# A change to a kernel

A Trainium2 kernel in raw Bass. Each change is traced through the code before it is run; then its result is given, and at the end why.

## The inputs

From the reference program:

~~~python
D_MODEL = 2048
BATCH = 1
SEQ = 512
DEPTH = 1
DEC_BATCH = 8
DEC_SEQ = 4
PAST_LEN = 1024
PAGE_SIZE = 128
N_META = 16
HEAD_DIM = 64
ATTN_WIDTH = D_MODEL // 2
N_HEADS = ATTN_WIDTH // HEAD_DIM
N_KV_HEADS = 2
GROUP = N_HEADS // N_KV_HEADS
KV_WIDTH = N_KV_HEADS * HEAD_DIM
WINDOW = 128
BLOCK = WINDOW
CONV_CH = D_MODEL - ATTN_WIDTH
CONV_WIDTH = 31
MIX_WIDTH = ATTN_WIDTH + CONV_CH
IN_COLS = ATTN_WIDTH + 2 * KV_WIDTH + 2 * CONV_CH
D_FF = 5504
FFN_CONV_WIDTH = 3
LN_EPS = 1e-5
ALPHA = (2 * DEPTH) ** 0.25
BETA = (8 * DEPTH) ** -0.25
kernel_name = 'hymba_conformer_swa_sink_convffn_step'
_drawn_inputs = setup_inputs
def setup_inputs(seed: int = 0) -> dict:
    key = jax.random.key(seed)
    ks = jax.random.split(key, 24)
    def nrm(k, shape, scale):
        return jax.random.normal(k, shape, jnp.float32) * scale
    return {
        'x_prompt': nrm(ks[0], (BATCH, SEQ, D_MODEL), 1.0),
        'x_sample': nrm(ks[1], (DEC_BATCH, DEC_SEQ, D_MODEL), 1.0),
        'state_attn_k': nrm(ks[2], (DEPTH, DEC_BATCH, WINDOW, N_KV_HEADS, HEAD_DIM), 1.0),
        'state_attn_v': nrm(ks[3], (DEPTH, DEC_BATCH, WINDOW, N_KV_HEADS, HEAD_DIM), 1.0),
        'state_conv': nrm(ks[4], (DEPTH, DEC_BATCH, CONV_WIDTH - 1, CONV_CH), 0.5),
        'state_ffn_conv': nrm(ks[5], (DEPTH, DEC_BATCH, FFN_CONV_WIDTH - 1, 2 * D_FF), 1.0),
        'meta_tokens': nrm(ks[6], (N_META, D_MODEL), 1.0),
        'w_in': nrm(ks[7], (DEPTH, D_MODEL, IN_COLS), D_MODEL ** -0.5),
        'b_in': nrm(ks[8], (DEPTH, IN_COLS), 0.02),
        'attn_sinks': nrm(ks[9], (DEPTH, N_HEADS), 1.0),
        'conv_w': nrm(ks[10], (DEPTH, CONV_WIDTH, CONV_CH), CONV_WIDTH ** -0.5),
        'conv_b': nrm(ks[11], (DEPTH, CONV_CH), 0.02),
        'conv_ln_g': 1.0 + nrm(ks[12], (DEPTH, CONV_CH), 0.02),
        'conv_ln_b': nrm(ks[13], (DEPTH, CONV_CH), 0.02),
        'w_out': nrm(ks[14], (DEPTH, MIX_WIDTH, D_MODEL), MIX_WIDTH ** -0.5 * BETA),
        'b_out': nrm(ks[15], (DEPTH, D_MODEL), 0.02),
        'ln1_g': 1.0 + nrm(ks[16], (DEPTH, D_MODEL), 0.02),
        'ln1_b': nrm(ks[17], (DEPTH, D_MODEL), 0.02),
        'ffn_w_up': nrm(ks[18], (DEPTH, D_MODEL, 2 * D_FF), D_MODEL ** -0.5),
        'ffn_conv_w': nrm(ks[19], (DEPTH, FFN_CONV_WIDTH, 2 * D_FF), FFN_CONV_WIDTH ** -0.5),
        'ffn_conv_b': nrm(ks[20], (DEPTH, 2 * D_FF), 0.02),
        'ffn_w_down': nrm(ks[21], (DEPTH, D_FF, D_MODEL), D_FF ** -0.5 * BETA),
        'ln2_g': 1.0 + nrm(ks[22], (DEPTH, D_MODEL), 0.02),
        'ln2_b': nrm(ks[23], (DEPTH, D_MODEL), 0.02),
    }
def setup_inputs(seed=0):
    import zlib
    import numpy as np
    out = dict(_drawn_inputs(seed))
    spreads = {}
    factors = {'b_in': 2.712,
     'attn_sinks': 8.0,
     'conv_b': 6.563,
     'conv_ln_g': 8.0,
     'conv_ln_b': 8.0,
     'b_out': 3.197,
     'ln1_g': 2.787,
     'ln1_b': 2.713,
     'ffn_conv_b': 6.999,
     'ln2_g': 2.828,
     'ln2_b': 2.878}
    for name, (base, spread) in spreads.items():
        noise = np.random.default_rng([zlib.crc32(name.encode()), seed]).standard_normal(out[name].shape)
        drawn = base * np.exp(spread * noise) if base else spread * noise
        out[name] = __import__('jax').numpy.asarray(drawn.astype(out[name].dtype))
    for name, factor in factors.items():
        out[name] = (out[name] * factor).astype(out[name].dtype)
    return out
~~~

## The kernel

This version passes the check below. Parts that the changes do not touch are left out, as marked.

~~~python
from contextlib import ExitStack, contextmanager
import numpy as np
import concourse.bass as bass
from concourse import mybir
F32 = mybir.dt.float32
F32R = mybir.dt.float32r
BF16 = mybir.dt.bfloat16
ALU = mybir.AluOpType
ACT = mybir.ActivationFunctionType
AX = mybir.AxisListType
P = 128
D_MODEL = 2048
SEQ, N_META = 512, 16
# ... lines 14 to 16 left out
TOK = N_PROMPT + N_SAMPLE
HALF = TOK // 2
REST = N_PROMPT - HALF
FTAPS = 3
D0 = N_META
U0 = D0 - (FTAPS - 1)
W0 = U0 - U0 % 4
# ... lines 24 to 27 left out
W_TOK, D_TOK = TOK - W0, TOK - D0
# ... lines 29 to 38 left out
FT = D_FF // P
# ... lines 40 to 43 left out
X_PART = 2
# ... lines 45 to 51 left out
OUT_A = OUT0 + KT
UP0 = OUT_A + 2 * KT
N_PROD = 7
N_UP = N_PROD * FT
SLOTS = 3
HT = W_TOK // 2
# ... lines 58 to 69 left out
HD = (D0 + TOK) // 2 - D0
BANK_OF = (4, 5, 6, 5, 4, 5, 6)
# ... lines 72 to 78 stand in the diff
ALL_COMB = KT + 5 * GROUPS
T_AT = {2: 1, 3: 2, 1: 3, 5: 4}
# ... lines 81 to 95 left out
H_COLS = H_PROMPT + DEC_B * H_SEQ
H_OUT = H_COLS - (FTAPS - 1)
H_FIRST = W0 + HT - U0
H_MID = N_PROMPT - (W0 + HT)
KEYS_S = WINDOW + N_SAMPLE
XS = 4 * KEYS_S
# ... lines 102 to 104 left out
QUARTER = D_TOK // 4
Q_MEAN, Q_SQUARE, RSTD_BANK = 4, 6, 2
C_QUARTER = W_TOK // 4
# ... lines 108 to 125 left out
def build(nc, dram):
    ctx = ExitStack()
    with ctx:
        base = (nc.sbuf_base + 63) // 64 * 64
        big = KT * TOK * 4
        def at(name, shape, dtype, offset):
            assert offset % 32 == 0 and offset + int(np.prod(shape[1:])) * 4 // (2 if dtype == BF16 else 1) \
                <= nc.sbuf_usable_end - base, name
            return nc.alloc_sbuf_tensor_at(name, shape, dtype, offset=base + offset)
# ... lines 135 to 143 left out
        r1, r2 = 0, 2 * big
# ... lines 145 to 156 left out
        early = Region(r2 + big // 2, r2 + big)
# ... lines 158 to 184 left out
        left = Region(keep.at, nc.sbuf_usable_end - base)
# ... lines 186 to 196 left out
        w_hi3 = at("w_hi3", [P, 1024], F32R, r2 + big)
        w_lo3 = at("w_lo3", [P, 1024], F32R, r2 + big + 4096)
        xn = at("xn", [P, 2, TOK], F32, left.at)
        down_start = left.at
# ... lines 201 to 212 stand in the diff
        d_s3 = [down_at("d_s3", [P, PAIRS * P]), None]
        first_raw = [at(f"first_raw{i}", [P, F_TILES * P], F32, down_at.at + i * F_TILES * P * 4) for i in range(3)]
# ... lines 215 to 221 left out
        ln = Region(4 * big, comb_end)
        ln_shift1 = ln("ln_shift1", [P, TOK])
# ... lines 224 to 229 stand in the diff
        sq2 = at("sq2", [P, 2, TOK], F32, spare_slots(1))
        ln_rstd2 = at("ln_rstd2", [P, TOK], F32, spare_slots(2, 1))
        ln_mu2 = at("ln_mu2", [P, TOK], F32, spare_slots(2, 2))
        ln_sum2 = at("ln_sum2", [P, TOK], F32, spare_slots(3))
        f_hi = at("f_hi", [P, 8, 2 * HT], F32R, big + POS[0] * 64 * HT)[:, PAIRS:, :]
        f_lo = at("f_lo", [P, 8, 2 * HT], F32R, big + POS[1] * 64 * HT)[:, PAIRS:, :]
        f_raw = at("f_raw", [P, 8, 2 * HT], F32, big + POS[1] * 64 * HT)[:, PAIRS:, :]
# ... lines 237 to 240 left out
        ff = Region(r1, big)
        raw_a22 = ff("raw_a22", [P, 1024])
        u_two = ff("u_two", [P, HT])
        u_three = ff("u_three", [P, HT])
        assert ff.at <= 4 * TOK * 4
        raw_a12 = ff("raw_a12", [P, 1024])
        hbuf = ff("hbuf", [P, 2, H_COLS])
# ... lines 248 to 252 left out
        acc = ctx.enter_context(nc.psum_tensor("acc", [P, 4, 2, 512], F32))
# ... lines 254 to 269 left out
        def bank(b, c0=0, c1=HT):
            return acc[:, b // 2, b % 2, c0:c1]
        def whi(n):
            return w_hi[:, n % SLOTS, :] if n % SLOTS < 2 else w_hi2[:, :]
        def wlo(n):
            return w_lo[:, n % SLOTS, :] if n % SLOTS < 2 else w_lo2[:, :]
# ... lines 276 to 299 left out
        first_half, second_half = slice(W0, W0 + HT), slice(W0 + HT, TOK)
# ... lines 301 to 303 left out
        def out_hi(i):
            return w_hi[:, i % 3, :] if i % 3 < 2 else w_hi3[:, :]
        def out_lo(i):
            return w_lo[:, i % 3, :] if i % 3 < 2 else w_lo3[:, :]
# ... lines 308 to 314 stand in the diff
        def group_rows(g, t, h):
# ... lines 316 to 320 left out
        def twice(b):
            return bank(b).unsqueeze(1).broadcast_to([P, 2, HT])
        def prod_comb(j, k, b):
            return comb[:, POS[j], k, b, :]
        def sem(name):
            return ctx.enter_context(nc.semaphore(name))
        x_loaded = [sem(f"x_loaded{i}") for i in range(KT // X_PART)]
# ... lines 328 to 333 left out
        hi_ready, lo_ready, half_used = sem("hi_ready"), sem("lo_ready"), sem("half_used")
# ... lines 335 to 346 left out
        a11_in, s1_in, s3_in, a12_in, a22_in = sem("a11_in"), sem("s1_in"), sem("s3_in"), sem("a12_in"), sem("a22_in")
        s1_summed, s3_summed, s2_made, s4_made, s2_loaded, s2_first, s4_first = sem("s1_summed"), sem("s3_summed"), sem("s2_made"), sem("s4_made"), sem("s2_loaded"), sem("s2_first"), sem("s4_first")
        up_hi, up_lo, up_used = sem("up_hi"), sem("up_lo"), sem("up_used")
        x1_ready, x1_early, x1_spilled, comb_hi, comb_ready, t_made = sem("x1_ready"), sem("x1_early"), sem("x1_spilled"), sem("comb_hi"), sem("comb_ready"), sem("t_made")
        p1_copied, u2_made, u3_made = sem("p1_copied"), sem("u2_made"), sem("u3_made")
        c11_made, c12_made, c21_made, c22_made = sem("c11_made"), sem("c12_made"), sem("c21_made"), sem("c22_made")
# ... lines 353 to 371 left out
        def _(sp):
# ... lines 373 to 406 left out
            def quarter(f, q):
                return dram["w_up"][bass.ds(f * 4 + q, 1)].rearrange("a p c -> (a p) c")
            def load_a11(f):
                sp.dma_start(raw_a11[:, :], quarter(f, 0)).then_inc(a11_in, 16)
            def load_s1(f):
                sp.dma_start(sum_1[:, :], quarter(f, 2)).then_inc(s1_in, 16)
            def load_s3(f):
                sp.dma_start(sum_3[:, :], quarter(f, 0)).then_inc(s3_in, 16)
            def load_a12(f):
                sp.dma_start(raw_a12[:, :], quarter(f, 1)).then_inc(a12_in, 16)
            def load_a22(f):
                sp.dma_start(raw_a22[:, :], quarter(f, 3)).then_inc(a22_in, 16)
# ... lines 419 to 421 left out
            def up_loads(f, p):
                sp.wait_ge(s2_made, f)
                sp.wait_ge(up_lo, nth(f, 0))
                load_a11(f + 1)
                sp.wait_ge(up_lo, nth(f, 2))
                load_s1(f + 1)
                sp.wait_ge(up_lo, nth(f, 3))
                load_s3(f + 1)
                sp.wait_ge(up_lo, nth(f, 4))
                sp.wait_ge(s4_made, f)
                load_a12(f + 1)
                spill(f - 1, p)
                sp.wait_ge(up_lo, nth(f, 5))
                load_a22(f + 1)
            for i in range(N_PASS):
                if i == 2:
                    sp.wait_ge(ln_out, CT)
                if i == KT + 4:
                    sp.wait_ge(attn_out, KT)
# ... lines 441 to 452 stand in the diff
            sp.wait_ge(t_made, 8)
# ... lines 454 to 456 left out
            sp.wait_ge(up_lo, nth(0, 2))
# ... lines 458 to 460 left out
            sp.wait_ge(up_lo, nth(0, 3))
            load_s3(1)
            sp.wait_ge(x1_spilled, 64)
            sp.wait_ge(t_made, 16)
# ... lines 465 to 474 stand in the diff
            def load_pair(p):
# ... lines 476 to 486 left out
            def load_d_a11(b):
                sp.dma_start(d_a11[:, :], quarter_down(b, 0)).then_inc(a11_in, 16)
# ... lines 489 to 498 left out
            sp.wait_ge(up_lo, last + 3)
            load_d_a11(0)
            load_d_s1(0)
            sp.wait_ge(up_lo, last + 4)
# ... lines 503 to 567 left out
        def _(pe):
            def half(n, slot, a, rhs_hi, rhs_lo, cut, k0=0, nk=8, first=True, last=True, ready=None):
                pe.wait_ge(lo_ready, n + 1)
                for k in range(nk):
# ... lines 572 to 575 left out
                    for q, (wt, x) in enumerate(terms):
                        for h, (c0, c1) in enumerate(cut):
                            mm = pe.matmul(acc[:, a, h, 0:c1 - c0], wt[:, slot, w], x[:, t, c0:c1],
                                           start=first and k == 0 and q == 0, stop=last and k == nk - 1 and q == 2)
                mm.then_inc(half_used, 1)
            def row_tile(n, slot, a, k, t, rhs_hi, rhs_lo, cut, start, stop):
                w = slice(k * P, (k + 1) * P)
                for q, (wt, x) in enumerate([(w_hi, rhs_hi), (w_hi, rhs_lo), (w_lo, rhs_hi)]):
                    for h, (c0, c1) in enumerate(cut):
                        mm = pe.matmul(acc[:, a, h, 0:c1 - c0], wt[:, slot, w], x[:, t, c0:c1],
                                       start=start and q == 0, stop=stop and q == 2)
                return mm
            def pair(n, accs, rhs_hi, rhs_lo, cut, k0, order, ready, nk=8, first=True, last=True):
                done = [0, 0]
                for slot in order:
# ... lines 591 to 595 left out
                    mm = row_tile(n, slot, accs[slot], k, k0 + k, rhs_hi, rhs_lo, cut, first and k == 0, last and k == nk - 1)
# ... lines 597 to 606 left out
            def stat(a, which, src, cut):
                for h, (c0, c1) in enumerate(cut):
                    mm = pe.matmul(acc[:, a, h, 0:c1 - c0], ones[:, which, :], src[:, c0:c1], start=True, stop=True)
# ... lines 610 to 620 left out
            def scores(j, first):
# ... lines 622 to 626 left out
                for pair in range(2):
                    for r in (2 * pair, 2 * pair + 1):
                        for kv in range(N_KV):
                            o, c = slice(kv * HEAD, (kv + 1) * HEAD), (r % 2) * 256
                            mm = pe.matmul(S(2 * kv + pair)[:, c:c + 256], q_s[o, N_META + P * r:N_META + P * (r + 1)],
                                           kT[o, P * r:P * r + 256], start=True, stop=True)
                    mm.then_inc(scores_ready, 1)
            def turn(j):
                for i, b in enumerate(BANKS):
                    pe.wait_ge(probs_ready, j * 4 + i + 1)
                    for c in range(4):
                        mm = pe.transpose(S(b)[:, c * P:(c + 1) * P], probs[:, b, c * P:(c + 1) * P], ident[:, :])
                    mm.then_inc(turned, 1)
            def weigh(j):
                for n, b in enumerate(BANKS):
                    pe.wait_ge(turned_out, j * 4 + n + 1)
                    o = slice(b // 2 * HEAD, (b // 2 + 1) * HEAD)
                    for i in range(2):
                        r = b % 2 * 2 + i
                        for t in range(2):
                            mm = pe.matmul(S(0)[o, r * P:(r + 1) * P], v_tok[:, r + t, o],
# ... lines 648 to 672 left out
            def small_parts(k):
# ... lines 674 to 678 left out
                for kv in range(N_KV):
# ... lines 680 to 689 left out
                    mm = pe.matmul(acc[:, 0, kv, 2 * KEYS_S:2 * KEYS_S + N_META], q_meta[o, :, :].rearrange("p j t -> p (j t)"),
# ... lines 691 to 709 left out
            for kv in range(N_KV):
                mm = pe.transpose(acc[0:N_META, 1, 0, kv * P:(kv + 1) * P], xs[:, XS + kv * N_META:XS + (kv + 1) * N_META], ident[:, :])
# ... lines 712 to 715 left out
            for kv in range(N_KV):
# ... lines 717 to 725 left out
                mm = pe.matmul(out[o, 2 * P:3 * P], v_small[0:N_META, 1, o], small_meta[0:N_META, kv, :], start=True, stop=True)
# ... lines 727 to 729 left out
            def out_conv(i):
# ... lines 731 to 736 left out
                for k in range(8):
# ... lines 738 to 742 left out
                    for q, (wt, x) in enumerate(((out_hi(i), conv_hi), (out_hi(i), conv_lo), (out_lo(i), conv_hi))):
                        mm = pe.matmul(bank(4 + m % 4), wt[:, w], x[:, k, half_cols[h]], start=k == 0 and q == 0, stop=k == 7 and q == 2)
# ... lines 745 to 758 left out
            def quarters(b, src, which, first, count):
                for g in range(4):
                    t0 = first + g * count
                    mm = pe.matmul(acc[32 * g:32 * g + 32, b // 2, b % 2, 0:count], ones[:, which, 0:32], src[:, t0:t0 + count],
# ... lines 763 to 774 left out
            quarters(C_MEAN, ln_sum, 0, W0, C_QUARTER).then_inc(stat_mm, 1)
            pe.wait_ge(conv_sq_added, CT)
            quarters(C_SQUARE, conv_sq, 0, W0, C_QUARTER).then_inc(stat_mm, 1)
# ... lines 778 to 782 left out
            for g in range(4):
                mm = pe.matmul(acc[:, 3, g // 2, (g % 2) * C_QUARTER:(g % 2 + 1) * C_QUARTER],
                               ident[:, 32 * g:32 * g + 1].broadcast_to([P, P]), c_rstd, start=True, stop=True)
            mm.then_inc(stat_mm, 1)
# ... lines 787 to 792 left out
            for i in range(N_OUT):
# ... lines 794 to 800 left out
            def stat_term(a, src, cut, start, stop):
# ... lines 802 to 837 stand in the diff
                up_product(f, 5, n + 5, made[3])
                pe.wait_ge(c22_made, f + 1)
# ... lines 840 to 855 stand in the diff
                    pe.wait_ge(f_out, d - 3)
                elif d == 0:
                    pe.wait_ge(c11_made, FT)
# ... lines 859 to 861 left out
            def first_tile(d):
                n = N_UP + d
                pe.wait_ge(up_lo, n + 1)
                pe.wait_ge(f_lo_made, F_TILES)
                first_free(d)
                for t in range(F_TILES):
                    for q, (wt, x) in enumerate(((whi(n), f_hi), (whi(n), f_lo), (wlo(n), f_hi))):
                        for h in range(2):
                            mm = pe.matmul(acc[:, (d + 2) % 4, h, 0:HD], wt[:, t * P:(t + 1) * P], x[:, t, h * HD:(h + 1) * HD],
                                           start=t == 0 and q == 0, stop=t == F_TILES - 1 and q == 2)
                mm.then_inc(up_used, 1)
# ... lines 873 to 888 left out
            def down_product(b, s):
# ... lines 890 to 895 left out
                for e in range(PAIRS):
                    p = PAIRS * c + e
                    for q, (wt, lo) in enumerate(((whi(n), 0), (whi(n), 1), (wlo(n), 0))):
                        mm = pe.matmul(bank(a, 0, HD), wt[:, e * P:(e + 1) * P], item(j, p, lo),
# ... lines 900 to 917 left out
            for g in range(4):
                mm = pe.matmul(bank(RSTD_BANK + g, 0, QUARTER), ones[32 * g:32 * g + 1, 2, :], q_rstd[32 * g:32 * g + 1, :],
# ... lines 920 to 922 left out
        def _(act):
# ... lines 924 to 1084 left out
            def row_mean(h):
                act.wait_ge(row_stat, 2 * h + 1)
                act.activation(ln_mu[:, half_cols[h]], bank(2 * h), ACT.Copy).then_inc(row_mu, 1)
# ... lines 1088 to 1093 left out
            def comb_top(j, k, src):
                act.activation(prod_comb(j, k, 0), src, ACT.Copy).then_inc(comb_hi, 1)
# ... lines 1096 to 1103 left out
            for m in range(KT):
# ... lines 1105 to 1112 left out
                if m == 4:
                    conv_dev()
# ... lines 1115 to 1122 stand in the diff
                    row_square(i - 2)
                if i == KT + 2:
# ... lines 1125 to 1127 left out
            for i in range(2):
                row_square(N_OUT - 2 + i)
                if N_OUT + i - KT - 6 in ROWS_AT:
                    first_rows(ROWS_AT.index(N_OUT + i - KT - 6))
# ... lines 1132 to 1134 left out
                    act.wait_ge(sq_summed, max(1, q - 2))
                act.activation(sq2[:, q % 2, D0:], resid[:, last_row(q), D0:], ACT.Square).then_inc(squared, 1)
# ... lines 1137 to 1143 stand in the diff
            def hi_s2(f, n):
                if isinstance(f, int) and f == 0:
# ... lines 1146 to 1155 left out
            def hi_a12(f, n):
                act.wait_ge(a12_in, f * 16)
                up_hi_of(n, raw_a12)
# ... lines 1159 to 1169 left out
            act.wait_ge(half_used, UP0)
            act.wait_ge(up_used, 1)
            act.activation(p_one[:, :], bank(4), ACT.Copy).then_inc(p1_copied, 1)
            hi_s2(0, 1)
            def second_rows(g):
                act.wait_ge(row_scaled, KT + 2 * g + 2)
# ... lines 1176 to 1181 stand in the diff
                act.wait_ge(t_made, 4 * g + T_AT[j])
# ... lines 1183 to 1208 stand in the diff
                if not (isinstance(f, int) and f == 0):
                    act.wait_ge(prod_done, f)
                act.activation(tbuf[:, a, :], hbuf[:, a, 0:H_OUT], ACT.Identity, scale=pcol("ffn_w", f * 6 + 3 * a),
# ... lines 1212 to 1216 left out
            def tap0_gate(f):
                act.wait_ge(c11_made, f + 1)
# ... lines 1219 to 1222 left out
                act.activation(tbuf[:, 0, :], tbuf[:, 0, :], ACT.Silu).then_inc(silu_done, 1)
            def up_first(f, n):
# ... lines 1225 to 1258 stand in the diff
                act.activation(whi(n)[:, 0:src.shape[-1]], src, ACT.Copy).then_inc(up_hi, 1)
            def first_top(d):
                act.wait_ge(up_used, N_UP + d - 2)
                act.wait_ge(out_in[d % 3], (len(range(d % 3, N_PASS, 3)) + d // 3 + 1) * 16)
                weight_top(N_UP + d, first_raw[d % 3][:, :])
            def down_top(b, s):
                n = DOWN0 + N_PROD * b + s
                act.wait_ge(up_used, n - 2)
                if s == 0:
                    act.wait_ge(a11_in, 16 * (FT + b))
# ... lines 1269 to 1314 left out
            def early_top(p, k):
                if k in (5, 6, 7):
                    raw_top((0, 4, 6)[k - 5], p)
                elif 1 <= k <= 4:
                    sum_item_top((2, 3, 1, 5)[k - 1], p)
# ... lines 1320 to 1407 left out
        def _(dve):
# ... lines 1409 to 1592 left out
            def cut_lo(which, k, split):
                dve.wait_ge(cut_hi, LN_BASE[which] + k + 1)
                dst, hi = split
# ... lines 1596 to 1604 left out
            def residual(ct):
# ... lines 1606 to 1609 left out
                if ct < N_PLAIN:
                    dve.wait_ge(half_used, OUT0 + ct + 1)
# ... lines 1612 to 1622 left out
                dve.wait_ge(half_used, OUT0 + ct + 1)
                dve.scalar_tensor_tensor(out=halves(r), in0=AW(a), scalar=pcol("b_out", ct), in1=halves(x), op0=ALU.add,
                                         op1=ALU.add).then_inc(attn_out, 1)
            def row_shift(ct):
                r = resid[:, ct, W0:]
                dve.wait_ge(attn_out, ct + 1)
                if ct:
                    dve.scalar_tensor_tensor(out=r, in0=r, scalar=pcol("b_out", ct), in1=ln_shift1[:, W0:], op0=ALU.add,
                                             op1=ALU.subtract).then_inc(row_shifted, 1)
                else:
                    dve.tensor_tensor(r, r, ln_shift1[:, W0:], ALU.subtract).then_inc(row_shifted, 1)
            def prep_out(i):
# ... lines 1635 to 1642 stand in the diff
                if m < N_PLAIN:
                    dve.wait_ge(row_shifted, m + 1)
                else:
                    dve.wait_ge(attn_out, m + 1)
                dve.tensor_tensor(r, r, bank(4 + m % 4), ALU.add).then_inc(row_added, 1)
            def row_variance(h):
# ... lines 1649 to 1651 left out
                st.did(dve.tensor_tensor(ln_sum[:, t], bank(2 * h), ln_mu[:, t], ALU.mult))
                st.wait()
                st.did(dve.tensor_tensor(ln_rstd1[:, t], bank(2 * h + 1), ln_sum[:, t], ALU.subtract))
                st.wait()
                dve.tensor_scalar(ln_rstd1[:, t], ln_rstd1[:, t], 0.0, LN_EPS, ALU.max, ALU.add).then_inc(row_var, 1)
            def row_inverse(h):
                t = half_cols[h]
                dve.wait_ge(row_std, h + 1)
                dve.reciprocal(bank(2 * h + 1), ln_rstd1[:, t]).then_inc(row_rstd, 1)
            def first_scale(k):
                dve.wait_ge(row_rstd, 2)
                rows = [resid[:, k + 8 * t, first_half] for t in range(2)]
                for r in rows:
                    dve.tensor_tensor(r, r, bank(0), ALU.subtract).then_inc(row_off, 1)
                for t, r in enumerate(rows):
                    dve.wait_ge(row_off, 2 * k + t + 1)
                    dve.tensor_tensor(r, r, bank(1), ALU.mult).then_inc(row_scaled, 1)
            def comb_low(j, k, src, count):
                dve.wait_ge(comb_hi, count)
                dve.tensor_tensor(prod_comb(j, k, 1), src, prod_comb(j, k, 0).bitcast(F32), ALU.subtract).then_inc(comb_ready, 1)
# ... lines 1672 to 1691 left out
                    cut_lo(0, m - LN_AT - 1, (conv_lo, conv_hi))
            for i in range(N_OUT):
# ... lines 1694 to 1699 stand in the diff
                    row_inverse(0)
                if i - KT - 5 in ROWS_AT:
                    first_scale(ROWS_AT.index(i - KT - 5))
                if i - KT - 7 in ROWS_AT:
                    first_low(ROWS_AT.index(i - KT - 7))
            row_add(N_OUT - 1)
            for k in range(8):
                if ROWS_AT[k] + KT + 7 >= N_OUT:
                    first_low(k)
            def up_lo_of(n, src):
                dve.tensor_tensor(wlo(n), src[:, :], whi(n).bitcast(F32), ALU.subtract).then_inc(up_lo, 1)
            def low(f, j, n, src):
                dve.wait_ge(up_hi, nth(f, j))
                up_lo_of(n + j, src)
# ... lines 1714 to 1720 stand in the diff
                dve.wait_ge(up_lo, nth(f, 1))
                dve.tensor_tensor(sum_2[:, :], sum_2[:, :], raw_a12[:, :], ALU.add).then_inc(s4_made, 1)
            dve.wait_ge(row_added, 2 * KT)
            row_variance(1)
            def centre(g):
                for t in range(2):
                    r = group_rows(g, t, 1)
                    dve.tensor_tensor(r, r, twice(2), ALU.subtract).then_inc(row_off, 1)
            def stretch(g):
                dve.wait_ge(row_rstd, 3)
                for t in range(2):
                    r = group_rows(g, t, 1)
                    dve.wait_ge(row_off, KT + 2 * g + t + 1)
                    dve.tensor_tensor(r, r, twice(3), ALU.mult).then_inc(row_scaled, 1)
# ... lines 1735 to 1740 stand in the diff
                dve.wait_ge(t_made, 4 * g + T_AT[2])
                dve.scalar_tensor_tensor(out=t_of[1], in0=t_of[2], scalar=-1.0, in1=b22, op0=ALU.mult, op1=ALU.subtract).then_inc(t_made, 1)
                dve.wait_ge(t_made, 4 * g + T_AT[1])
                dve.scalar_tensor_tensor(out=t_of[5], in0=t_of[1], scalar=-1.0, in1=b21, op0=ALU.mult, op1=ALU.subtract).then_inc(t_made, 1)
            def lows_of(j, g):
                dve.wait_ge(t_made, 4 * g + 4)
                src = group_rows(g, 1, 1) if j == 6 else group_sum(j, g)
                dve.wait_ge(comb_hi, KT + (1, 2, 3, 5, 6).index(j) * GROUPS + g + 1)
                dve.tensor_tensor(group_comb(j, g, 1), src, group_comb(j, g, 0).bitcast(F32), ALU.subtract).then_inc(comb_ready, 1)
# ... lines 1750 to 1764 left out
            low(0, 2, 0, sum_1)
# ... lines 1766 to 1768 left out
            def seqs(ap):
                return ap.rearrange("p (s t) -> p s t", s=DEC_B)
# ... lines 1771 to 1777 stand in the diff
                    dve.wait_ge(taps_done[0], f)
                prompt, sample = second(0)
                dve.tensor_tensor(prompt, bank(6, 0, H_MID), u_two[:, 0:H_MID], ALU.add)
                dve.tensor_tensor(sample, seqs(bank(6, H_MID)), seqs(u_two[:, H_MID:]), ALU.add).then_inc(c12_made, 1)
            def c22(f):
                dve.wait_ge(u3_made, f + 1)
                if not (isinstance(f, int) and f == 0):
                    dve.wait_ge(saved[1], f)
                    dve.wait_ge(taps_done[1], f)
                prompt, sample = second(1)
                dve.scalar_tensor_tensor(out=prompt, in0=bank(6, 0, H_MID), scalar=-1.0, in1=u_three[:, 0:H_MID], op0=ALU.mult, op1=ALU.subtract)
# ... lines 1789 to 1804 stand in the diff
                    if k == 2:
                        dve.wait_ge(tap1_done[a], f + 1)
                    dve.scalar_tensor_tensor(out=tbuf[:, a, :], in0=hbuf[:, a, k:k + H_OUT], scalar=pcol("ffn_w", f * 6 + (3 * a + k)),
                                             in1=tbuf[:, a, :], op0=ALU.mult, op1=ALU.add).then_inc(tap1_done[a] if k == 1 else taps_done[a], 1)
            def gated(f, p):
                dve.wait_ge(silu_done, f + 1)
                dve.wait_ge(taps_done[1], f + 1)
                if not (isinstance(f, int) and f < 3):
                    dve.wait_ge(act_spilled, f * 16 - 32)
                dve.tensor_tensor(prod_f[:, p, 0:SEQ], tbuf[:, 0, 0:SEQ], tbuf[:, 1, 0:SEQ], ALU.mult)
                v = [bass.AP(tensor=tbuf, offset=a * H_OUT + H_PROMPT, ap=[[2 * H_OUT, P], [H_SEQ, DEC_B], [1, DEC_T]]) for a in range(2)]
                dve.tensor_tensor(seqs(prod_f[:, p, SEQ:D_TOK]), v[0], v[1], ALU.mult).then_inc(prod_done, 1)
            def up_block(f, n, p, last=False):
                c12(f - 1)
                low(f, 2, n, sum_1)
                taps(f - 1, 1)
# ... lines 1821 to 1827 stand in the diff
                u3(f)
                c22(f)
                low(f, 6, n, sum_2)
                if not last:
                    low(f + 1, 0, n + 7, raw_a11)
                    make_s2(f + 1)
                    c21(f)
                    low(f + 1, 1, n + 7, sum_2)
            for g in range(GROUPS):
                lows_of(2, g)
            low(0, 3, 0, sum_3)
# ... lines 1839 to 1842 left out
            low(0, 5, 0, raw_a22)
# ... lines 1844 to 1846 left out
            dve.wait_ge(x1_spilled, 64)
            c22(0)
# ... lines 1849 to 1855 stand in the diff
            up_block(1, N_PROD, 0)
            up_block(2, 2 * N_PROD, 1)
            up_block(3, 3 * N_PROD, 2)
            with dve.Fori(0, (FT - 7) // 3) as i:
                for b in range(3):
                    up_block(i * 3 + (4 + b), N_PROD * (4 + b), b)
            for f in range(FT - 3, FT - 1):
                up_block(f, N_PROD * f, (f - 1) % 3)
            def weight_low(n, src):
                dve.wait_ge(up_hi, n + 1)
                cols = src.shape[-1]
                dve.tensor_tensor(wlo(n)[:, 0:cols], src, whi(n)[:, 0:cols].bitcast(F32), ALU.subtract).then_inc(up_lo, 1)
            def first_act_low(a):
                dve.wait_ge(f_hi_made, a + 1)
                dve.tensor_tensor(f_lo[:, a, 0:D_TOK], f_raw[:, a, 0:D_TOK], f_hi[:, a, 0:D_TOK].bitcast(F32), ALU.subtract).then_inc(f_lo_made, 1)
# ... lines 1871 to 1879 left out
            def make_d_s2(b):
                dve.wait_ge(s1_sums[b % 2], nth_sum(b))
                dve.wait_ge(a11_in, 16 * (FT + b))
# ... lines 1883 to 2173 left out
            def quarter(f, q):
                return dram["w_up"][bass.ds(f * 4 + q, 1)].rearrange("a p c -> (a p) c")
# ... lines 2176 to 2194 left out
            def up_block(f):
                save(f - 1, 0, c12_made)
                history(f, 1)
                sum_s1(f + 1)
                history(f, 0)
                sum_s3(f + 1)
                save(f, 1, c22_made)
# ... lines 2202 to 2357 left out
~~~

## The check

Each version is built for the chip and then run in the instruction-level simulator with its race detector on. The run must end, and the outputs must be finite and agree with the reference within bounds. A version can fail by a data race, a semaphore race, a deadlock, NaN or inf, wrong values, a read of memory that it has not written, or a refusal by the build. The simulator fills memory that was never written with NaN and refuses most reads of bytes that still belong to an earlier tile. The race detector takes semaphore waits and drains, with what follows from them, as order. Queue order serves between TensorE's matmuls and transposes, except in the row-tile case below; on another engine it does not order a compute instruction's write after an earlier compute instruction's read, whatever the distance. It also counts as data races, when nothing orders them, two engines on one PSUM bank and 32-partition quadrant, reads included; two matmuls from different row tiles of one tiling mode into one bank and quadrant; and two Pool instructions in which different Q7 cores both read or both write the same 16 partitions, the cores being counted from each operand's start partition. A wait on an engine's compute instruction covers its earlier compute instructions. Most reads of SBUF or PSUM bytes last written under another tensor's name are refused, padding included.

## Change 1, to the kernel above

~~~diff
--- before.py
+++ after.py
@@ -72,7 +72,9 @@
 POS = (0, 2, 3, 4, 1, 5, 6)
 N_OUT = 2 * KT
 N_PASS = N_OUT + 2
-ORDER0 = (1, 3, 4, 5, 2, 6, 7)
+MADE = ((3, 5, 6, 7, 4, 8, 9), (1, 10, 11, 12, 2, 13, 14))
+USED = ((1, 5, 6, 7, 3, 8, 9), (2, 10, 11, 12, 4, 13, 14))
+EARLY_AT = (10, 13)
 SUMMED = KT - 4
 ROWS_AT = (0, 1, 3, 4, 5, 7, 8, 10)
 GROUPS = 4
@@ -201,12 +203,14 @@
         raw_a11 = left("raw_a11", [P, 1024])
         sum_1 = left("sum_1", [P, 1024])
         sum_3 = left("sum_3", [P, 1024])
+        spare_at = left.at
         left("spare", [P, SPARE, TOK])
         ln_mu = at("ln_mu", [P, TOK], F32, left.at - 2 * TOK * 4)
         ln_rs = at("ln_rs", [P, TOK], F32, left.at - 3 * TOK * 4)
         tb = at("tb", [P, 2, TOK], F32, left.at - TOK * 4)
         sum_2 = left("sum_2", [P, 1024])
         p_one = left("p_one", [P, HT])
+        p_one1 = at("p_one1", [P, HT], F32, spare_at + 2 * TOK * 4)
         down_at = Region(down_start, left.at)
         d_a11 = down_at("d_a11", [P, PAIRS * P])
         d_s1 = [down_at("d_s1", [P, PAIRS * P]), None]
@@ -224,6 +228,9 @@
         ln.at = 4 * big + 3328
         ln_sq1 = ln("ln_sq1", [P, 2, TOK])
         ln_rstd1 = ln("ln_rstd1", [P, TOK])
+        early_hi = [at("early_hi0", [P, 1024], F32R, r2 + 4 * TOK * 4), at("early_hi1", [P, 1024], F32R, r2 + big + 8192)]
+        early_lo = [ln("early_lo0", [P, 1024], F32R), at("early_lo1", [P, 1024], F32R, r2 + big + 12288)]
+        early_a12 = at("early_a12", [P, 1024], F32, r2 + big + 12288)
         def spare_slots(r, n=0):
             return big + (r * 8 + 4) * 8 * HT + n * D_TOK * 4 - D0 * 4
         ln_sq2 = at("ln_sq2", [P, 2, TOK], F32, spare_slots(0))
@@ -308,7 +315,15 @@
         def out_raw(i):
             return stage[:, i % 3, :] if i % 3 < 2 else sum_3[:, :]
         def nth(f, j):
-            return f * N_PROD + j + 1 if not (isinstance(f, int) and f == 0) else ORDER0[j]
+            return f * N_PROD + j + 1 if not (isinstance(f, int) and f < 2) else MADE[f][j]
+        def nth_used(f, j):
+            return f * N_PROD + j + 1 if not (isinstance(f, int) and f < 2) else USED[f][j]
+        def block_one(f):
+            return isinstance(f, int) and f == 1
+        def first_product(f):
+            return p_one1[:, :] if block_one(f) else p_one[:, :]
+        def c11_bank(f):
+            return 7 if block_one(f) else 4
         def row_and_square(m, h):
             square = 2 * KT + m % 4
             return resid[:, m:square + 1:square - m, half_cols[h]]
@@ -441,12 +456,15 @@
                     sp.dma_start(sum_2[:, :], dram["w_up"][2]).then_inc(s2_loaded, 16)
                     load_s1(0)
                 load_out(i)
-            sp.wait_ge(up_lo, 1)
+                if i == 3:
+                    sp.wait_ge(half_used, OUT_A)
+                    load_a11(1)
+                    sp.dma_start(early_a12[:, :], quarter(1, 1)).then_inc(x_loaded[0], 16)
+            sp.wait_ge(up_lo, nth(0, 0))
             load_s3(0)
             def spill_rows(k, done):
                 sp.wait_ge(x1_ready, KT + 4 * (k // 2) + 4)
                 sp.dma_start(dram["x1_spill"][:, k::8, :], resid[:, k:KT:8, D0:]).then_inc(done, 16)
-            load_a11(1)
             for k in range(4):
                 spill_rows(k, x1_early)
             sp.wait_ge(x1_early, 64)
@@ -465,10 +483,11 @@
             load_a12(1)
             sp.wait_ge(up_lo, nth(0, 5))
             load_a22(1)
+            up_loads(1, 0)
             with sp.Fori(0, (FT - 4) // 3) as i:
                 for b in range(3):
-                    up_loads(i * 3 + (1 + b), b)
-            for f in range(FT - 3, FT - 1):
+                    up_loads(i * 3 + (2 + b), (1 + b) % 3)
+            for f in range(FT - 2, FT - 1):
                 up_loads(f, (f - 1) % 3)
             def load_first(d):
                 sp.dma_start(first_raw[d % 3][:, :], dram["w_first"][M_FIRST[d]]).then_inc(out_in[d % 3], 16)
@@ -802,36 +821,37 @@
                 for h, (c0, c1) in enumerate(cut):
                     mm = pe.matmul(acc[:, a, h, 0:c1 - c0], ones[:, 1, :], src[:, c0:c1], start=start, stop=stop)
                 return mm
-            def up_row(hi, lo, j, k, start, stop):
-                for q, (wt, b) in enumerate(((hi, 0), (hi, 1), (lo, 0))):
-                    mm = pe.matmul(bank(BANK_OF[j]), wt[:, k * P:(k + 1) * P], prod_comb(j, k, b), start=start and q == 0,
+            def up_row(hi, lo, b, j, k, start, stop):
+                for q, (wt, c) in enumerate(((hi, 0), (hi, 1), (lo, 0))):
+                    mm = pe.matmul(bank(b), wt[:, k * P:(k + 1) * P], prod_comb(j, k, c), start=start and q == 0,
                                    stop=stop and q == 2, skip_group_check=True)
                 return mm
-            def early_product(i, j):
-                pe.wait_ge(up_lo, ORDER0[j])
+            def early_product(f, j, hi, lo):
+                pe.wait_ge(up_lo, nth(f, j))
                 for k in range(8):
-                    mm = up_row(out_hi(i), out_lo(i), j, k, j == 0 and k == 0, k == 7)
+                    mm = up_row(hi, lo, c11_bank(f), j, k, j == 0 and k == 0, k == 7)
                 mm.then_inc(up_used, 1)
             def up_product(f, j, n, made=None):
                 pe.wait_ge(up_lo, nth(f, j))
                 for k in range(8):
                     if made is not None and k % 2 == 0:
                         pe.wait_ge(comb_ready, made + k // 2 + 1)
-                    mm = up_row(whi(n), wlo(n), j, k, j < 3 and k == 0, k == 7)
+                    mm = up_row(whi(n), wlo(n), BANK_OF[j], j, k, j < 3 and k == 0, k == 7)
                 mm.then_inc(up_used, 1)
             def up_block(f, n):
-                pe.wait_ge(c11_made, f)
-                up_product(f, 0, n)
+                if not block_one(f):
+                    pe.wait_ge(c11_made, f)
+                    up_product(f, 0, n)
                 pe.wait_ge(c21_made, f)
                 up_product(f, 1, n + 1)
                 pe.wait_ge(c12_made, f)
                 up_product(f, 2, n + 2)
-                up_rest(f, n)
-            def up_rest(f, n, first=False):
+                up_rest(f, n, early=block_one(f))
+            def up_rest(f, n, first=False, early=False):
                 made = [KT + p * GROUPS if first else None for p in range(5)]
                 pe.wait_ge(u2_made, f + 1)
                 up_product(f, 3, n + 3, made[2])
-                if not first:
+                if not early:
                     pe.wait_ge(p1_copied, f + 1)
                     up_product(f, 4, n + 4)
                 pe.wait_ge(u3_made, f + 1)
@@ -840,16 +860,20 @@
                 up_product(f, 6, n + 6, made[4])
             pe.wait_ge(row_added, 2 * KT)
             pe.wait_ge(comb_ready, KT)
-            early_product(N_OUT, 0)
+            early_product(0, 0, out_hi(N_OUT), out_lo(N_OUT))
+            early_product(1, 0, early_hi[0], early_lo[0])
             pe.wait_ge(p1_copied, 1)
-            early_product(N_OUT + 1, 4)
+            early_product(0, 4, out_hi(N_OUT + 1), out_lo(N_OUT + 1))
+            pe.wait_ge(p1_copied, 2)
+            early_product(1, 4, early_hi[1], early_lo[1])
             for j in (1, 2):
                 up_product(0, j, j, KT + (j - 1) * GROUPS)
-            up_rest(0, 0, first=True)
+            up_rest(0, 0, first=True, early=True)
+            up_block(1, N_PROD)
             with pe.Fori(0, (FT - 4) // 3) as i:
                 for b in range(3):
-                    up_block(i * 3 + (1 + b), N_PROD * (1 + b))
-            for f in range(FT - 3, FT):
+                    up_block(i * 3 + (2 + b), N_PROD * (2 + b))
+            for f in range(FT - 2, FT):
                 up_block(f, N_PROD * f)
             def first_free(d):
                 if d >= 4:
@@ -1115,8 +1139,16 @@
                     shift_out(1, 0, halves(ln_shift1[:, toks(1)]))
                 if LN_AT <= m < LN_AT + CT:
                     ln_tile(0, m - LN_AT, ACT.Silu, "cln_g", "cln_b", conv_hi)
+            def early_top(k):
+                if k:
+                    act.wait_ge(x_loaded[0], 32)
+                else:
+                    act.wait_ge(a11_in, 16)
+                act.activation(early_hi[k][:, :], (raw_a11, early_a12)[k][:, :], ACT.Copy).then_inc(up_hi, 1)
             for i in range(N_OUT):
                 prep_out(i + 2)
+                if i in EARLY_AT:
+                    early_top(EARLY_AT.index(i))
                 if i - KT - 6 in ROWS_AT:
                     first_rows(ROWS_AT.index(i - KT - 6))
                 if i >= 2:
@@ -1137,7 +1169,7 @@
             def up_hi_of(n, src):
                 act.activation(whi(n), src[:, :], ACT.Copy).then_inc(up_hi, 1)
             def slot_free(f, j):
-                act.wait_ge(up_used, f * N_PROD + (j - 2))
+                act.wait_ge(up_used, f * N_PROD + (j - 2) if not (isinstance(f, int) and f < 2) else nth_used(f, j - 3))
             def hi_a11(f, n):
                 act.wait_ge(a11_in, f * 16)
                 up_hi_of(n, raw_a11)
@@ -1176,6 +1208,9 @@
                 for t in range(2):
                     for k in (2 * g, 2 * g + 1):
                         x1_tile(1, k + 8 * t)
+                if g == 1:
+                    act.wait_ge(up_used, nth_used(1, 0))
+                    act.activation(first_product(1), bank(c11_bank(1)), ACT.Copy).then_inc(p1_copied, 1)
             def group_top(j, g, src):
                 act.activation(group_comb(j, g, 0), src, ACT.Copy).then_inc(comb_hi, 1)
             def sum_top(j, g):
@@ -1183,26 +1218,26 @@
                 group_top(j, g, group_sum(j, g))
             second_rows(0)
             second_rows(1)
-            act.wait_ge(up_lo, 2)
+            act.wait_ge(up_lo, nth(0, 4))
             hi_s1(0, 2)
             sum_top(1, 0)
             second_rows(2)
             sum_top(1, 1)
             second_rows(3)
             sum_top(1, 2)
-            act.wait_ge(up_used, 2)
+            act.wait_ge(up_used, nth_used(0, 4))
             hi_s3(0, 3)
             sum_top(1, 3)
             for j in (2, 3, 5):
                 for g in range(GROUPS):
                     sum_top(j, g)
                 if j == 3:
-                    act.wait_ge(up_used, ORDER0[2])
+                    act.wait_ge(up_used, nth_used(0, 2))
                     hi_a22(0, 5)
             for g in range(GROUPS):
                 act.wait_ge(x1_ready, KT + 4 * g + 4)
                 group_top(6, g, group_rows(g, 1, 1))
-            act.wait_ge(up_used, ORDER0[3])
+            act.wait_ge(up_used, nth_used(0, 3))
             hi_s4(0, 6)
             def tap0(f, a):
                 act.wait_ge(hist_in[a], f + 1)
@@ -1225,34 +1260,41 @@
                 slot_free(f, 2)
                 hi_s1(f, n + 2)
                 tap0_up(f - 1)
-                act.wait_ge(up_used, f * N_PROD + 1)
-                act.activation(p_one[:, :], bank(4), ACT.Copy).then_inc(p1_copied, 1)
+                if not block_one(f):
+                    act.wait_ge(up_used, f * N_PROD + 1)
+                    act.activation(p_one[:, :], bank(4), ACT.Copy).then_inc(p1_copied, 1)
                 hi_s3(f, n + 3)
                 tap0_gate(f - 1)
-                slot_free(f, 4)
-                hi_a12(f, n + 4)
+                if not block_one(f):
+                    slot_free(f, 4)
+                    hi_a12(f, n + 4)
                 silu(f - 1)
                 slot_free(f, 5)
                 hi_a22(f, n + 5)
                 slot_free(f, 6)
                 hi_s4(f, n + 6)
-                act.wait_ge(up_used, f * N_PROD + 5)
+                act.wait_ge(up_used, nth_used(f, 4))
                 act.wait_ge(taps_done[0], f)
-                act.activation(hbuf[:, 0, 0:H_FIRST], bank(4, U0 - W0), ACT.Copy).then_inc(c11_made, 1)
+                act.activation(hbuf[:, 0, 0:H_FIRST], bank(c11_bank(f), U0 - W0), ACT.Copy).then_inc(c11_made, 1)
             def up_next(f, n):
-                hi_a11(f + 1, n + 7)
-                slot_free(f, 8)
+                if not (isinstance(f, int) and f == 0):
+                    hi_a11(f + 1, n + 7)
+                    slot_free(f, 8)
+                else:
+                    act.wait_ge(up_used, nth_used(0, 5))
                 hi_s2(f + 1, n + 8)
             act.wait_ge(x1_early, 64)
             act.wait_ge(x1_spilled, 64)
             act.wait_ge(comb_ready, ALL_COMB)
             act.activation(hbuf[:, 0, 0:H_FIRST], bank(4, U0 - W0), ACT.Copy).then_inc(c11_made, 1)
             up_next(0, 0)
+            up_first(1, N_PROD)
+            up_next(1, N_PROD)
             with act.Fori(0, (FT - 4) // 3) as i:
                 for b in range(3):
-                    up_first(i * 3 + (1 + b), N_PROD * (1 + b))
-                    up_next(i * 3 + (1 + b), N_PROD * (1 + b))
-            for f in range(FT - 3, FT - 1):
+                    up_first(i * 3 + (2 + b), N_PROD * (2 + b))
+                    up_next(i * 3 + (2 + b), N_PROD * (2 + b))
+            for f in range(FT - 2, FT - 1):
                 up_first(f, N_PROD * f)
                 up_next(f, N_PROD * f)
             def weight_top(n, src):
@@ -1635,8 +1677,12 @@
                 if i < N_OUT:
                     dve.wait_ge(hi_ready, OUT_A + i + 1)
                 else:
-                    dve.wait_ge(up_hi, i - N_OUT + 1)
+                    dve.wait_ge(up_hi, i - N_OUT + 3)
                 dve.tensor_tensor(out_lo(i), out_raw(i), out_hi(i).bitcast(F32), ALU.subtract).then_inc(lo_ready if i < N_OUT else up_lo, 1)
+            def early_low(k):
+                dve.wait_ge(up_hi, k + 1)
+                dve.tensor_tensor(early_lo[k][:, :], (raw_a11, early_a12)[k][:, :], early_hi[k][:, :].bitcast(F32),
+                                  ALU.subtract).then_inc(up_lo, 1)
             def row_add(i):
                 m, r = i % KT, resid[:, i % KT, half_cols[i // KT]]
                 dve.wait_ge(half_used, OUT_A + i + 1)
@@ -1694,6 +1740,8 @@
                 if i >= 1:
                     row_add(i - 1)
                 prep_out(i + 2)
+                if i - 1 in EARLY_AT:
+                    early_low(EARLY_AT.index(i - 1))
                 if i == KT + 3:
                     row_variance(0)
                 if i == KT + 4:
@@ -1714,7 +1762,7 @@
             def make_s2(f):
                 dve.wait_ge(s1_summed, f * 16 + 16)
                 dve.wait_ge(a11_in, f * 16)
-                dve.wait_ge(up_lo, f * N_PROD)
+                dve.wait_ge(up_lo, nth(f - 1, 6))
                 dve.tensor_tensor(sum_2[:, :], sum_1[:, :], raw_a11[:, :], ALU.add).then_inc(s2_made, 1)
             def make_s4(f):
                 dve.wait_ge(a12_in, f * 16)
@@ -1735,6 +1783,8 @@
             def sums_of(g):
                 b11, b12, b21, b22 = group_rows(g, 0, 0), group_rows(g, 0, 1), group_rows(g, 1, 0), group_rows(g, 1, 1)
                 t_of = {j: group_sum(j, g) for j in (1, 2, 3, 5)}
+                if g == 2:
+                    dve.wait_ge(up_used, nth_used(1, 4))
                 dve.wait_ge(x1_ready, KT + 4 * g + 4)
                 dve.tensor_tensor(t_of[2], b11, b12, ALU.subtract).then_inc(t_made, 1)
                 dve.tensor_tensor(t_of[3], b22, b12, ALU.subtract).then_inc(t_made, 1)
@@ -1771,7 +1821,7 @@
             def second(a):
                 return hbuf[:, a, H_FIRST:H_PROMPT], seqs(hbuf[:, a, H_PROMPT:H_COLS])[:, :, 2:H_SEQ]
             def c12(f):
-                dve.wait_ge(up_used, f * N_PROD + 7)
+                dve.wait_ge(up_used, nth_used(f, 6))
                 dve.wait_ge(u2_made, f + 1)
                 if not (isinstance(f, int) and f == 0):
                     dve.wait_ge(saved[0], f)
@@ -1789,16 +1839,16 @@
                 dve.scalar_tensor_tensor(out=sample, in0=seqs(bank(6, H_MID)), scalar=-1.0, in1=seqs(u_three[:, H_MID:]), op0=ALU.mult,
                                          op1=ALU.subtract).then_inc(c22_made, 1)
             def c21(f):
-                dve.wait_ge(up_used, f * N_PROD + 6)
-                dve.scalar_tensor_tensor(out=hbuf[:, 1, 0:H_FIRST], in0=bank(5, U0 - W0), scalar=-1.0, in1=p_one[:, U0 - W0:], op0=ALU.mult,
+                dve.wait_ge(up_used, nth_used(f, 5))
+                dve.scalar_tensor_tensor(out=hbuf[:, 1, 0:H_FIRST], in0=bank(5, U0 - W0), scalar=-1.0, in1=first_product(f)[:, U0 - W0:], op0=ALU.mult,
                                          op1=ALU.subtract).then_inc(c21_made, 1)
             def u2(f):
-                dve.wait_ge(up_used, nth(f, 1))
+                dve.wait_ge(up_used, nth_used(f, 1))
                 dve.wait_ge(p1_copied, f + 1)
-                dve.tensor_tensor(u_two[:, :], bank(5), p_one[:, :], ALU.add).then_inc(u2_made, 1)
+                dve.tensor_tensor(u_two[:, :], bank(5), first_product(f), ALU.add).then_inc(u2_made, 1)
             def u3(f):
-                dve.wait_ge(up_used, nth(f, 3))
-                dve.tensor_tensor(u_three[:, :], bank(5), p_one[:, :], ALU.add).then_inc(u3_made, 1)
+                dve.wait_ge(up_used, nth_used(f, 3))
+                dve.tensor_tensor(u_three[:, :], bank(5), first_product(f), ALU.add).then_inc(u3_made, 1)
             def taps(f, a):
                 dve.wait_ge(tap0_done[a], f + 1)
                 for k in (1, 2):
@@ -1821,7 +1871,8 @@
                 low(f, 3, n, sum_3)
                 taps(f - 1, 0)
                 u2(f)
-                low(f, 4, n, raw_a12)
+                if not block_one(f):
+                    low(f, 4, n, raw_a12)
                 make_s4(f)
                 low(f, 5, n, raw_a22)
                 gated(f - 1, p)
@@ -1849,7 +1900,6 @@
             low(0, 6, 0, sum_2)
             for g in range(GROUPS):
                 lows_of(6, g)
-            low(1, 0, N_PROD, raw_a11)
             make_s2(1)
             c21(0)
             low(1, 1, N_PROD, sum_2)
~~~

### Trace

1. Hunks in order.
- ORDER0 becomes tables MADE and USED; EARLY_AT = (10, 13).
- SBUF: p_one1 in spare; early_hi, early_lo, early_a12.
- Helpers: nth now indexes for f < 2; nth_used, block_one, first_product, c11_bank (bank 7 for block 1).
- SP: raw_a11 and early_a12 loaded after pass 3 on a11_in and x_loaded[0]; up_loads(1, 0) peeled; loop now starts at f = 2.
- PE: up_row takes a bank; four early products; block 1 skips j = 0 and 4; block 1 peeled.
- ACT: early_top twice; slot_free uses nth_used for f < 2; p_one1 copy at g == 1; waits renamed; up_first(1) and up_next(1) peeled.
- DVE: prep_out waits shifted by 2; early_low; make_s2, c12, c21, u2, u3 use tables; sums_of(2) waits for up_used; low(1, 0) and low(1, 4) dropped.

2. MADE against up_hi and up_lo. ACT issues early_top at i = 10 and 13 (counts 1, 2), then prep_out(N_OUT) and prep_out(N_OUT + 1) (3, 4), then s2, s1, s3, a22, s4 of block 0 (5, 6, 7, 8, 9). MADE[0] = (3,5,6,7,4,8,9) agrees. Block 1 then makes j = 1, 2, 3, 5, 6 as 10 to 14, and MADE[1] = (1,10,11,12,2,13,14) agrees. DVE's early_low at i = 11 and 14 gives up_lo 1 and 2. prep_out waits for `i - N_OUT + 3`, which is 3 and 4. Block 2 begins at 15, which the plain formula 2*7+0+1 gives.

3. USED against up_used. PE runs (0,0), (1,0), (0,4), (1,4) as 1 to 4, then (0,1), (0,2), (0,3), (0,5), (0,6) as 5 to 9, and block 1's five as 10 to 14. Both rows of USED agree.

4. Does the early phase itself close a cycle? early_product(0,0) needs up_lo 3, and early_product(1,0) needs 1. The p_one copy for block 0 waits for up_used 1. The p_one1 copy sits in second_rows(1) and waits for up_used 2, which PE reaches without further help from ACT. PE then waits `p1_copied, 1`, runs (0,4) on up_lo 4, waits `p1_copied, 2`, and runs (1,4) on up_lo 2. DVE's added `up_used, nth_used(1, 4)` = 4 at g == 2 needs ACT's second_rows(1), hence row_scaled KT + 4 from stretch(1). The DVE order of stretch and sums_of is in left-out lines; nothing printed puts stretch(1) after sums_of(2).

5. Bank 7. Its previous user is row_add with m % 4 == 3, and PE waits `row_added, 2 * KT` first. Between its two products ACT copies bank 7, and the `p1_copied, 2` wait orders the second write after that read. The first matmul of (1,0) has start=True and (1,4) accumulates, so the values hold. Block 1's bank-4 product is simply absent. That suspicion is answered by those waits.

6. early_a12 and early_lo[1] share bytes. DVE's early_low(1) reads early_a12 and writes early_lo1 over it, element for element, in one instruction. ACT read early_a12 earlier in the instruction giving up_hi 2, and DVE waits for that. The DMA wrote it under the name early_a12 and ACT waits `x_loaded[0], 32`. PE reads early_lo1 after up_lo 2. The previous occupants of r2 + big + 12288, of spare, and of ln beyond ln_rstd1 are partly in left-out lines, so they give no verdict.

7. The slots in block 1. up_first(1, 7) writes hi_s1 into whi(9), slot 0, whose last reader is n = 6, product (0,6), USED value 9. The wait is `slot_free(f, 2)`, the first line of up_first. Its new body is `f * N_PROD + (j - 2) if not (isinstance(f, int) and f < 2) else nth_used(f, j - 3)`. With f = 1, j = 2 the else branch calls nth_used(1, -1). There f is an int below 2, so the result is `USED[1][-1]`. In Python that is the last entry, 14, and not the 9 of block 0's last product.

8. Can up_used reach 14 while ACT stands there? ACT's increments of up_hi before that point are: two early, two prep_out, five of block 0, and hi_s2(1, 8) in up_next(0, 0), total 10. hi_s1(1, 9) would be the eleventh, and it comes after the wait on the same in-order queue. DVE's low(1, 2) waits `up_hi, nth(1, 2)` = 11, so up_lo stops at 10. PE's up_product(1, 2) waits `up_lo, nth(1, 2)` = 11, so up_used stops at 10 after (1,1). No other engine's printed code raises up_used. ACT needs 14, PE can give at most 10: a closed cycle ACT to PE to DVE to ACT.

9. Is the call perhaps never reached with integer 1? `up_first(1, N_PROD)` is printed just before the Fori, with a literal 1. The other calls for f = 1 give slot_free(1, 5) = USED[1][2] = 11, slot_free(1, 6) = USED[1][3] = 12 and slot_free(1, 8) = USED[1][5] = 13, each the true last reader of its slot (n = 9, 10, 12). In block 0 the code uses nth_used(0, 5) = 8 for n + 8 = 8, slot 2, last reader n = 5, right. Only j = 2 goes negative. For f = 2 the formula gives 14, which is right there.

10. The remaining places, briefly. Loop trips: (FT - 4)//3 with FT = 43 is 13 trips, covering f = 2 to 40, then range(41, 42) on SP and ACT, and range(41, 43) on PE. DVE takes 1, 2, 3, then 12 trips from 4 to 39, then 40 and 41. The sets agree. SP's `(1 + b) % 3` gives 1, 2, 0, following (f - 1) % 3. c12(0) now waits for 9 and c21(0) for 8, both correct.

11. Weighing. The riskiest memory accesses are the early buffers in reused regions, whose neighbours are partly unseen; no printed line shows a race there. The wait of step 7 is met on every schedule and cannot be satisfied. The forecast is that the run gets through block 0 and the second product of block 1, and then ACT, DVE and PE stand still for ever.

Verdict before the run: it deadlocks (chance of passing: 3 in 100).

### Result

The version deadlocked.

~~~text
DeadlockException: Deadlock detected!
simulate(): machine quiescent with 46 timeline(s) still parked — deadlock:
  core 0 I-11820: parked on SemWait { wait: SyncWait { sync_type: semaphore, id: 191, ant_name: Some("up_used"), wait_mode: sem_ge_imm, wait_value: Some(14), wait_reg: None }, receive_overhead_ns: 4 }
  core 0 I-15540: parked on SemWait { wait: SyncWait { sync_type: semaphore, id: 189, ant_name: Some("up_hi"), wait_mode: sem_ge_imm, wait_value: Some(11), wait_reg: None }, receive_overhead_ns: 7 }
  core 0 I-19030: parked on SemWait { wait: SyncWait { sync_type: semaphore, id: 214, ant_name: Some("taps_up"), wait_mode: sem_ge_reg, wait_value: None, wait_reg: Some("Pool_Pool___fori_18558_i_snap_18561") }, receive_overhead_ns: 8 }
  core 0 I-325: parked on SemWait { wait: SyncWait { sync_type: semaphore, id: 190, ant_name: Some("up_lo"), wait_mode: sem_ge_imm, wait_value: Some(11), wait_reg: None }, receive_overhead_ns: 0 }
  core 0 I-5494: parked on SemWait { wait: SyncWait { sync_type: semaphore, id: 190, ant_name: Some("up_lo"), wait_mode: sem_ge_imm, wait_value: Some(11), wait_reg: None }, receive_overhead_ns: 29 }
[cut]
~~~

## Trying a fix

Step 7 found it: `slot_free(1, 2)` becomes `USED[1][-1]`, the wait for `up_used` 14; the waits for `up_hi` and `up_lo` 11 are step 8's cycle. The message is cut. The repair is to supply 9, `nth_used(0, 6)`; the other printed `slot_free` calls keep nonnegative indices.

~~~diff
--- before.py
+++ after.py
@@ -1170,5 +1170,8 @@
                 act.activation(whi(n), src[:, :], ACT.Copy).then_inc(up_hi, 1)
             def slot_free(f, j):
-                act.wait_ge(up_used, f * N_PROD + (j - 2) if not (isinstance(f, int) and f < 2) else nth_used(f, j - 3))
+                if isinstance(f, int) and f < 2:
+                    act.wait_ge(up_used, nth_used(f, j - 3) if j > 2 else nth_used(f - 1, j + 4))
+                else:
+                    act.wait_ge(up_used, f * N_PROD + (j - 2))
             def hi_a11(f, n):
                 act.wait_ge(a11_in, f * 16)
~~~

For block 1 and `j` 2 the wait becomes `USED[0][6]`, 9, the last reader of slot 0, which PE reaches without block 1's later weights. Waits 11, 12 and 13 stay as they were, and blocks from 2 on keep the plain formula. No count or space changes. The remaining risk is a fault the deadlock hid, above all `p_one1` in `spare`, read until `c21(1)`, whose neighbours are partly left out. Chance of passing: 79 in 100.

The patched version passed the check.

The run confirms that ACT, DVE and PE get past block 1 and that the deadlock hid no second fault that the check sees, though the patched version was not run on a chip. The patch cures the fault: the wait for 9 is exactly the last reader of slot 0, adds no surplus order, and gives up no part of the change. The fear about `p_one1` rested on left-out lines, and the check did not bear it out.

## Why change 1 failed

A weight slot may be refilled once its last reader has finished, and a wait may ask only for a count that can be reached without the work queued behind that wait. Before the change `f * N_PROD + (j - 2)` gave 7 for block 1 and `j` 2, which was the count after block 0's last product, so the plain formula reached back across the block boundary. A Python table row cannot: its index -1 wraps to its own end.

A chip would hang too: the deciding rule is the code's own arithmetic, and the Trainium skill's page on debugging hangs lists unsatisfiable semaphore waits as a cause.

The trace in hindsight. The forecast of the trace was right, and for the real cause; steps 7 and 8 decided it. The phrase "the second product of block 1" in step 11 is true only of the index `j` = 1. In the order of step 3 that product, (1,1), is block 1's third, after (1,0) and (1,4), and with block 0's seven it makes `up_used` 10. Step 4 (order of `stretch` and `sums_of`) and step 6 (earlier occupants of the reused bytes) left questions to left-out lines. The patched version, whose code is the same there, passed, which settles both for the check, though not for a chip.

To carry over. When a linear semaphore count is replaced by a lookup table for the first blocks, evaluate every index expression at its smallest argument: an offset that used to reach into the previous block can go negative, and in Python it then silently selects an entry counted from the table's end: -1 is the last one.
